# A change to a kernel

A Trainium2 kernel in Tile for eight cores. Each change is traced through the code before it is run; then its result is given, and at the end why.

## The inputs

From the reference program:

~~~python
D_MODEL = 1024
BATCH = 1
SEQ = 256
DEPTH = 2
HEAD_DIM = 64
N_HEADS_GDN = 6
N_HEADS_DSW = 6
N_HEADS_SB = 4
D_GDN = N_HEADS_GDN * HEAD_DIM
D_DSW = N_HEADS_DSW * HEAD_DIM
D_SB = N_HEADS_SB * HEAD_DIM
D_MIX = D_GDN + D_DSW + D_SB
CONV_WIDTH = 4
GDN_CHUNK = 64
DSW_CONFIGS = ((128, 1), (512, 4), (2048, 16))
SB_BLOCK = 128
D_FF = 2816
N_EXPERTS = 8
TOP_K = 2
MOE_D_FF = 3584
PLE_DIM = 256
N_DENSE = (DEPTH + 1) // 2
N_MOE = DEPTH // 2
RMS_EPS = 1e-6
IN_SPLITS = (D_GDN,) * 4 + (N_HEADS_GDN,) * 2 + (D_DSW,) * 3 + (D_SB,) * 3
D_IN = 4 * D_GDN + 2 * N_HEADS_GDN + 3 * D_DSW + 3 * D_SB
kernel_name = 'hybrid_gdn_dilated_stickbreaking_moe'
F32 = jnp.float32
_drawn_inputs = setup_float32
def setup_float32(seed: int = 0) -> dict:
    key = jax.random.key(0)
    ks = jax.random.split(key, 24)
    def nrm(k, shape, scale):
        return scale * jax.random.normal(k, shape, F32)
    dt = jnp.exp(jax.random.uniform(ks[6], (DEPTH, N_HEADS_GDN), F32, math.log(1e-3), math.log(1e-1)))
    return {
        'x': nrm(ks[0], (BATCH, SEQ, D_MODEL), 1.0),
        'p': nrm(ks[1], (DEPTH, BATCH, SEQ, PLE_DIM), 1.0),
        'attn_norm_w': 1.0 + nrm(ks[2], (DEPTH, D_MODEL), 0.02),
        'w_in': nrm(ks[3], (DEPTH, D_MODEL, D_IN), D_MODEL ** -0.5),
        'conv_w': nrm(ks[4], (DEPTH, CONV_WIDTH, 3 * D_GDN), CONV_WIDTH ** -0.5),
        'a_log': jnp.log(jax.random.uniform(ks[5], (DEPTH, N_HEADS_GDN), F32, 1.0, 16.0)),
        'dt_bias': dt + jnp.log(-jnp.expm1(-dt)),
        'gdn_norm_w': 1.0 + nrm(ks[7], (DEPTH, HEAD_DIM), 0.02),
        'dsw_norm_w': 1.0 + nrm(ks[8], (DEPTH, HEAD_DIM), 0.02),
        'sb_norm_w': 1.0 + nrm(ks[9], (DEPTH, HEAD_DIM), 0.02),
        'w_out': nrm(ks[10], (DEPTH, D_MIX, D_MODEL), D_MIX ** -0.5),
        'ffn_norm_w': 1.0 + nrm(ks[11], (DEPTH, D_MODEL), 0.02),
        'ffn_w1': nrm(ks[12], (N_DENSE, D_MODEL, D_FF), D_MODEL ** -0.5),
        'ffn_w3': nrm(ks[13], (N_DENSE, D_MODEL, D_FF), D_MODEL ** -0.5),
        'ffn_w2': nrm(ks[14], (N_DENSE, D_FF, D_MODEL), D_FF ** -0.5),
        'router_w': nrm(ks[15], (N_MOE, D_MODEL, N_EXPERTS), D_MODEL ** -0.5),
        'moe_w1': nrm(ks[16], (N_MOE, N_EXPERTS, D_MODEL, MOE_D_FF), D_MODEL ** -0.5),
        'moe_w3': nrm(ks[17], (N_MOE, N_EXPERTS, D_MODEL, MOE_D_FF), D_MODEL ** -0.5),
        'moe_w2': nrm(ks[18], (N_MOE, N_EXPERTS, MOE_D_FF, D_MODEL), MOE_D_FF ** -0.5),
        'ple_proj': nrm(ks[19], (DEPTH, PLE_DIM, D_MODEL), PLE_DIM ** -0.5),
        'ple_norm_w': 1.0 + nrm(ks[20], (DEPTH, D_MODEL), 0.02),
        'ple_gate': nrm(ks[21], (DEPTH, D_MODEL, D_MODEL), D_MODEL ** -0.5),
        'final_norm_w': 1.0 + nrm(ks[22], (D_MODEL,), 0.02),
    }
def setup_float32(seed=0):
    import zlib
    import numpy as np
    out = dict(_drawn_inputs(seed))
    spreads = {}
    factors = {'gdn_norm_w': 18.714,
     'dsw_norm_w': 8.245,
     'sb_norm_w': 9.881,
     'ple_norm_w': 200.0,
     'final_norm_w': 22.621,
     'ffn_norm_w': 4.719}
    for name, (base, spread) in spreads.items():
        noise = np.random.default_rng([zlib.crc32(name.encode()), seed]).standard_normal(out[name].shape)
        drawn = base * np.exp(spread * noise) if base else spread * noise
        out[name] = jnp.asarray(drawn.astype(out[name].dtype))
    for name, factor in factors.items():
        out[name] = (out[name] * factor).astype(out[name].dtype)
    return out
def setup_inputs():
    return {k: jnp.asarray(v).astype(jnp.bfloat16) for k, v in setup_float32(0).items()}
~~~

## The kernel

This version passes the check below. Parts that the changes do not touch are left out, as marked.

~~~python
import numpy as np
import ml_dtypes
import concourse.bass as bass
from concourse import mybir
from concourse.kernels.custom_comms import mesh
F32 = mybir.dt.float32
BF = mybir.dt.bfloat16
H = mybir.dt.float16
AF = mybir.ActivationFunctionType
ALU = mybir.AluOpType
AX = mybir.AxisListType
RG = [list(range(8))]
C8 = ("core_a", "core_b", "hbm")
EPS = 1e-6
NEG = -1e30
NW = 9
def input_shard_spec():
    return {
        "w_out": (None, None, C8),
        "ffn_w1": (None, None, C8),
        "ffn_w3": (None, None, C8),
        "ffn_w2": (None, C8, None),
# ... lines 23 to 63 left out
def _bf_table():
# ... lines 65 to 70 left out
    dn[0:64] = 1.0 / 64
    lo = float(np.float32(ml_dtypes.bfloat16(EPS / 64)))
    if lo > EPS / 64:
        lo = float(np.float32(ml_dtypes.bfloat16(lo * (1 - 2.0**-8))))
    hi = float(np.float32(ml_dtypes.bfloat16(lo * (1 + 2.0**-7))))
    k = int(round((EPS - 64 * lo) / (hi - lo)))
    dn[64 : 64 + k] = hi
    dn[64 + k : 128] = lo
    parts += [i[:, None] < i[None, :], np.tile(i, (128, 1)), dn, np.where(i[:, None] >= i[None, :], -1.0, 0.0), -np.ones((128, 128))]
    return np.concatenate([np.asarray(p, np.float32) for p in parts], 1).astype(ml_dtypes.bfloat16)
def kernel(tc, ins, outs):
# ... lines 82 to 90 left out
    )
    V, S, T, G = nc.vector, nc.scalar, nc.tensor, nc.gpsimd
    pid = nc.sync.partition_id()
    h6 = nc.sync.snap(pid % 6)
    h4 = nc.sync.snap(pid // 2)
    vpid = nc.vector.partition_id()
    vh6 = nc.vector.snap(vpid % 6)
    wpool = tc.alloc_tile_pool(name="wpool", bufs=1)
    cpool = tc.alloc_tile_pool(name="cpool", bufs=1)
    lpool = tc.alloc_tile_pool(name="lpool", bufs=1)
    ppool = tc.alloc_tile_pool(name="ppool", bufs=1, space=bass.MemoryType.PSUM)
    pbufs = {"pb": 2, "pg": 3, "pd": 1, "pe": 2}
    pcyc = [0]
    def P(dt=F32, tag=None):
        if tag is None:
            tag = ("pb", "pg", "pe", "pd", "pg", "pb", "pe", "pg")[pcyc[0] % 8]
            pcyc[0] += 1
        return ppool.tile([128, 512 if dt == F32 else 1024], dt, name=tag, tag=tag, bufs=pbufs[tag])
    keep = {"idb", "ident_t", "idh", "col", "eps", "hT", "pg1", "pe1", "rw_b", "rw", "cfe", "sel8"}
    def ct(shape, dt, name, tag=None):
        pool = cpool if name in keep else lpool
        return pool.tile(shape, dt, name=name, tag=tag or name)
    S.preload_act_table_set("natural_log_exp_and_others")
    def wunit(pool, name):
        return pool.tile([128, 4096], BF, name=name, tag="wu", bufs=NW)
    xr = wunit(wpool, "xr")[:, 0:2048].rearrange("p (t d) -> p t d", t=2)
    ident_t = ct([128, 256], BF, "ident_t")
    arow = ct([8, 128], BF, "arow")
    nc.sync.dma_start(out=xr[:, 0], in_=ins["x"][0, 0:128, :])
    nc.scalar.dma_start(out=ident_t[:], in_=idb_d[:, 0:256])
    nc.scalar.dma_start(out=xr[:, 1], in_=ins["x"][0, 128:256, :])
    nc.scalar.dma_start(out=arow[:], in_=ins["attn_norm_w"][0].rearrange("(k p) -> k p", k=8))
    ident_b, ones_b = ident_t[:, 0:128], ident_t[:, 128:256]
    x_sb = ct([128, 2, 128], BF, "x_sb")
    nrow = ct([6, 128], BF, "nrow")
    idb = ct([128, 1600], BF, "idb")
    ident2_b, o64_b, m16_b, mL16_b, mL32_b, stri_b, iota_b = (
        idb[:, 256:512], idb[:, 512:640], idb[:, 640:768], idb[:, 768:896], idb[:, 896:1024], idb[:, 1024:1152], idb[:, 1152:1280],
    )
    dswn_b, sbtri_b, neg1_b = idb[:, 1280:1344], idb[:, 1344:1472], idb[:, 1472:1600]
    idh = ct([128, 128], H, "idh")
    V.tensor_copy(idh[:], ident_b)
    crow = ct([8, 192], BF, "crow")
    hrow = ct([4, 128], BF, "hrow")
# ... lines 135 to 138 left out
    def after(d, ins):
        tc.add_manual_dep(d.ins, ins.ins.name, mybir.DependencyInfo(mybir.DependencyClass.Sync, mybir.DependencyReason.DATA), reason="order")
    def order(a, b):
        tc.add_manual_dep(a.ins, b.ins.name, mybir.DependencyInfo(mybir.DependencyClass.NoSync, mybir.DependencyReason.SCHED_ONLY), reason="order")
    def ld(o_, i_, gate=None):
        d = nc.sync.dma_start(out=o_, in_=i_)
        if len(chain) >= 4:
            after(d, chain[-4])
        if gate is not None:
            after(d, gate)
        chain.append(d)
    def load_win(l, dma):
        w = ct([128, 8, 642], BF, f"w_in{l}", "w_in")
        wab = ct([128, 8, 12], BF, f"wab{l}", "wab")
        gsec = w_in[l, :, 0:1536].rearrange("(k p) (s h c) -> p k s h c", p=128, s=4, h=6)
        dsec = w_in[l, :, 1548:2700].rearrange("(k p) (s h c) -> p k s h c", p=128, s=3, h=6)
        ssec = w_in[l, :, 2700:3468].rearrange("(k p) (s h c) -> p k s h c", p=128, s=3, h=4)
        def g_(s_, d_):
            dma(w[:, :, d_ : d_ + 64], gsec[:, :, s_, bass.ds(h6, 1), :].rearrange("p k h c -> p k (h c)"))
        def a_(s_):
            o_ = 256 + 128 * s_
            dma(w[:, :, o_ : o_ + 64], dsec[:, :, s_, bass.ds(h6, 1), :].rearrange("p k h c -> p k (h c)"))
            dma(w[:, :, o_ + 64 : o_ + 128], ssec[:, :, s_, bass.ds(h4, 1), :].rearrange("p k h c -> p k (h c)"))
        g_(1, 0)
        g_(2, 64)
        dma(wab[:], w_in[l, :, 1536:1548].rearrange("(k p) c -> p k c", p=128))
        a_(2)
        if l == 0:
            ld(idb[:], idb_d[:])
        g_(0, 128)
        g_(3, 192)
        if l == 0:
            ld(cfe[:], cf_d[:, 0 : ne * 128])
            ld(cfl[:], cf_d[:, ne * 128 :])
        a_(0)
        a_(1)
        w_sb.append(w)
        wab_sb.append(wab)
    ne = 1
    cfe = ct([128, ne * 128], F32, "cfe")
    cfl = ct([128, cf_np.shape[1] - ne * 128], F32, "cfl")
    C = {n: (cfe[:, 128 * j : 128 * j + 128] if j < ne else cfl[:, 128 * (j - ne) : 128 * (j - ne) + 128]) for j, n in enumerate(names)}
# ... lines 181 to 203 left out
    nc.sync.dma_start(out=sbm_sb[:], in_=sbm_d[bass.ds(pid, 1)].rearrange("o p f -> (o p) f"))
    sel8 = ct([128, 8], F32, "sel8")
    hT = ct([128, 256], F32, "hT")
    col = ct([128, 24], F32, "col")
    V.memset(col[:], 0.0)
    V.memset(col[64:128, 18:19], 1.0)
    V.memset(col[64:128, 22:23], 1.0)
    colhf = ct([128, 8], F32, "colhf")
    nega = ct([128, 2], F32, "nega")
    def small_cols():
        psc = P(BF, "pd")
        T.transpose(psc[:, 0:8], crow[:, 64:192], ident_b[0:8, 0:8])
        T.transpose(psc[0:64, 8:16], crow[:, 0:64], ident_b[0:8, 0:8])
        order(V.tensor_copy(col[:, 7:15], psc[:, 0:8]), evac[0])
        order(V.tensor_copy(col[0:64, 15:23], psc[0:64, 8:16]), evac[0])
        colhf_copy = V.tensor_copy(colhf[:, 4:8], colh[:, 4:8])
        S.activation(nega[:], colhf[:, 4:6], AF.Exp)
        V.tensor_scalar_mul(nega[:], nega[:], -1.0)
        for l in range(2):
            d = ct([128, 8, 128], BF, f"diag{l}")
            for b in range(2):
                for j in range(4):
                    c_ = 7 + 8 * b + 4 * l + j
                    m = (V, G)[l].tensor_scalar_mul(d[:, 4 * b + j, :], ident_b, col[:, c_ : c_ + 1])
                    if l == 0:
                        order(colhf_copy, m)
            diag.append(d)
    def norm_cols():
        psc = P(BF, "pg")
        T.transpose(psc[:, 0:4], hrow[:], ident_b[0:4, 0:4])
        T.transpose(psc[:, 4:10], nrow[:], ident_b[0:6, 0:6])
        for t in range(2):
            T.transpose(psc[:, 128 + t * 128 : 256 + t * 128], x_sb[:, t, :], ident_b)
        V.tensor_copy(colhf[:, 0:4], psc[:, 0:4])
        V.tensor_scalar_mul(col[:, 1:7], psc[:, 4:10], 2.0**-5)
        V.tensor_copy(hT[:], psc[:, 128:384])
    diag = []
    eps = ct([128, 3], F32, "eps")
    V.memset(eps[:, 0:1], EPS)
    V.memset(eps[:, 1:2], 64 * EPS * EPS)
    V.memset(eps[:, 2:3], EPS * 2.0**-10)
    wo_a, wo_b, pg, pp_, pr = [], [], [], [], []
    def load_wo(l, gate=None):
        a = ct([128, 6, 128], BF, f"wo_a{l}")
        b = ct([64, 4, 128], BF, f"wo_b{l}")
        wo = ins["w_out"][l]
        ld(a[64:128], wo[0:384].rearrange("(r p) d -> p r d", p=64), gate)
        ld(a[0:64], wo[384:768].rearrange("(r p) d -> p r d", p=64), gate)
        ld(b[:], wo[768:1024].rearrange("(r p) d -> p r d", p=64), gate)
        wo_a.append(a)
        wo_b.append(b)
    def load_ple(l, gate=None):
        g = ct([128, 8, 128], BF, f"pg{l}")
        ld(g[:], ins["ple_gate"][l].rearrange("(k p) d -> p k d", p=128), gate)
        pg.append(g)
        w = ct([128, 2, 128], BF, f"pp{l}")
        ld(w[:], ins["ple_proj"][l].rearrange("(k p) d -> p k d", p=128), gate)
        pp_.append(w)
        r = ct([128, 2, 256], BF, f"pr{l}")
        ld(r[:], ins["p"][l, 0].rearrange("(t p) d -> p t d", p=128), gate)
        pr.append(r)
    w1f = wunit(wpool, "w1f")[:, 0:2816].rearrange("p (k f) -> p k f", k=8)
    w3f = wunit(wpool, "w3f")[:, 0:2816].rearrange("p (k f) -> p k f", k=8)
    w2f = wunit(wpool, "w2f")[:, 0:3072].rearrange("p (j d) -> p j d", j=3)
    mq = {}
    def load_unit(j, pool, gate=None):
        for n in ("moe_w1", "moe_w3"):
            if (n, j) in mq:
                continue
            m = wunit(pool, f"{n}_{j}")[:].rearrange("p (k f) -> p k f", k=8)
            mq[n, j] = m
            for kh in range(2):
                ld(
                    m[:, kh * 4 : kh * 4 + 4, :],
                    ins[n][0, 0, kh * 512 : kh * 512 + 512, j * 512 : j * 512 + 512].rearrange("(k p) f -> p k f", p=128),
                    gate,
                )
            if len(mq) == limit[0] and pool is wpool:
                break
    limit = [2]
# ... lines 284 to 287 left out
    ld(w2f[0:96, 2], ins["ffn_w2"][0, 256:352])
    load_ple(0)
    load_unit(0, wpool)
    apool = tc.alloc_tile_pool(name="apool", bufs=1)
    phase = [0]
    alias = {
        0: {"snd": "big", "rcv": "big", "allh": "big", "orecv": "big", "fa": "f512", "pgv": "fe", "pT": "fe", "dn": "fe"},
        1: {"snd": "big", "rcv": "big", "allh": "big", "fin": "me", "ye": "me", "mhid": "mhid", "xs": "big", "hsq": "f256", "hwf": "f256", "pgv": "f256", "Pr": "Pr"},
    }
    nbuf = {0: {"big": 3, "f512": 2, "fe": 2}, 1: {"big": 2, "me": 2, "f256": 4}}
    def at(shape, dt, tag, bufs=None):
        name = tag
        tag = alias[phase[0]].get(tag, tag)
        bufs = nbuf[phase[0]].get(tag, bufs)
        return apool.tile(shape, dt, name=name, tag=tag, bufs=bufs or 1)
    pe_sb = [None, None]
    def ple_front(l):
        pst = P(BF)
        for t in range(2):
            for k in range(2):
                T.transpose(pst[:, k * 256 + t * 128 : k * 256 + t * 128 + 128], pr[l][:, t, k * 128 : k * 128 + 128], ident_b)
        pT = at([128, 2, 256], BF, "pT")
        V.tensor_copy(pT[:].rearrange("p k t -> p (k t)"), pst[:, 0:512])
        psp = P()
        for k in range(2):
            T.matmul(psp[:, 0:256], lhsT=pp_[l][:, k, :], rhs=pT[:, k, :], start=(k == 0), stop=(k == 1))
        pe = ct([128, 256], F32, f"pe{l}")
        S.copy(pe[:], psp[:, 0:256])
        pe_sb[l] = pe
    def gather(wcol, router=False, tokmajor=False, src=None):
        nx = 18 if router else 2
        moved = src is not None
        src = src if moved else hT[:]
        hw32 = at([128, 128], F32, "hw")
        stat = at([128, nx], F32, "stat", 2)
        hw = hw32[:].bitcast(H)
        hsq = at([128, 256], BF, "hsq")
        S.activation(hsq[:], src, AF.Square)
        if tokmajor:
            h16 = at([128, 256], H, "h16")
            V.tensor_scalar_mul(h16[:], src, wcol)
            pst_ = P(H)
            for t in range(2):
                T.transpose(pst_[:, t * 128 : t * 128 + 128], h16[:, t * 128 : t * 128 + 128], idh[:])
            V.tensor_copy(hw[:, 0:256], pst_[:, 0:256])
        else:
            V.tensor_scalar_mul(hw[:, 0:256], src, wcol)
        if router:
            hwf = at([128, 256], F32, "hwf")
            V.tensor_scalar_mul(hwf[:], src, wcol)
        pss = P()
        for t in range(2):
            T.matmul(pss[:, t * 9 : t * 9 + 1], lhsT=hsq[:, t * 128 : t * 128 + 128], rhs=ones_b[:, 0:1], start=True, stop=True)
            if router:
                T.matmul(pss[:, t * 9 + 1 : t * 9 + 9], lhsT=hwf[:, t * 128 : t * 128 + 128], rhs=rw[:, 0:8], start=True, stop=True)
        S.copy(stat[:].rearrange("p (t c) -> p t c", t=2), pss[:, 0:18].rearrange("p (t c) -> p t c", t=2)[:, :, 0 : nx // 2])
        if moved:
            V.tensor_copy(hT[:], src)
        all32 = at([128, 8, 128], F32, "allh")
        allst = at([128, 8, nx], F32, "allst", 2)
        with tc.collective(replica_groups=RG, shared_outs=[all32[:], allst[:]], sems=2) as cc:
            s0, s1 = cc.sems
            n0 = cc.remote_dma_broadcast_einops(all32[:], hw32[:], remote_sem=s0, repeat="R p f -> S p R f")
            n1 = cc.remote_dma_broadcast_einops(allst[:], stat[:], remote_sem=s1, repeat="R p f -> S p R f")
            cc.wait_inc(s0, n0, acquire=[all32[:]])
            cc.wait_inc(s1, n1, acquire=[allst[:]])
        warm(hw[:, 0:256], 11)
        ss = at([128, nx], F32, "ss", 2)
        gate[0] = V.tensor_reduce(ss[:], allst[:].rearrange("p r c -> p c r"), axis=AX.X, op=ALU.add)
        return all32[:].bitcast(H), ss
    def warm(rhs, n):
        ps = P()
        for _ in range(n):
            T.matmul(ps[:, 0:256], lhsT=ident_b, rhs=rhs, start=True, stop=True)
    gate = [None]
    def rstd_from(dst, ps_ap, e=0, scale=1.0):
        p, b0 = ps_ap.shape[0], ps_ap.base_partition()
        S.activation(dst, ps_ap, AF.Ln, bias=eps[b0 : b0 + p, e : e + 1], scale=scale)
        S.activation(dst, dst, AF.Exp, scale=-0.5)
    def rstd_col(ss_ap):
        r = at([128, 2], F32, "rcol", 2)
        rstd_from(r[:], ss_ap, e=2, scale=2.0**-20)
        return r
    def rstd_bc(rcol):
        r16 = at([128, 2], H, "r16", 2)
        V.tensor_copy(r16[:], rcol[:])
        ps = P(tag="pg") if phase[0] == 0 else P()
        for t in range(2):
            T.matmul(ps[:, t * 128 : t * 128 + 128], lhsT=r16[:, t : t + 1].to_broadcast([128, 128]), rhs=ident_b, start=True, stop=True)
        r = at([128, 256], F32, "rstd")
        S.copy(r[:], ps[:, 0:256])
        return r
    def table(after, name):
        d = S.preload_act_table_set(name)
        tc.add_manual_dep(
            d.ins, after.ins.name,
            mybir.DependencyInfo(mybir.DependencyClass.NoSync, mybir.DependencyReason.SCHED_ONLY), reason="table",
        )
    def sigmoid(ap):
        S.activation(ap, ap, AF.Exp, scale=-1.0)
        S.activation(ap, ap, AF.Ln, bias=1.0)
        S.activation(ap, ap, AF.Exp, scale=-1.0)
    def bcast(ap2, n):
        return ap2.unsqueeze(1).to_broadcast([ap2.shape[0], n, ap2.shape[1]])
    def mixer(l, allh, st):
        w, wab_raw = w_sb[l], wab_sb[l]
        psA = [P(tag="pb"), P(tag="pb")]
        vab = P(tag="pd")
        psB = P(tag="pe")
        def proj(ps, o_, c_):
            for k in range(8):
                pm = T.matmul(ps[:, o_ : o_ + 256], lhsT=w[:, k, c_ : c_ + 128], rhs=allh[:, k, 0:256], start=(k == 0), stop=(k == 7))
                if l == 0 and c_:
                    order(pm, conv_op[0])
        rcol = rstd_col(st[:])
        rbc = rstd_bc(rcol)
        proj(psA[0], 0, 0)
        xin = at([128, 2, 260], H, "xin")
# ... lines 406 to 410 left out
        def conv_silu(b, sv):
            xin_op.append(V.tensor_tensor(xin[:, b, 4:260], psA[b][:, 0:256], rbc[:], op=ALU.mult))
            pc = P(tag="pg")
            for j in range(4):
                cm = T.matmul(pc[:, 0:256], lhsT=diag[l][:, 4 * b + j, :], rhs=xin[:, b, 1 + j : 257 + j], start=(j == 0), stop=(j == 3))
            conv_op.append(cm)
            sg = at([128, 256], F32, "sg", 2)
            V.tensor_scalar_max(sg[:], pc[:, 0:256], -40.0)
            sigmoid(sg[:])
            V.tensor_mul(sv, pc[:, 0:256], sg[:])
        qf = at([128, 256], H, "qf")
# ... lines 422 to 424 left out
        def attn_evac():
            V.scalar_tensor_tensor(qf[0:64], in0=psB[0:64, 0:256], scalar=0.125, in1=rbc[0:64, :], op0=ALU.mult, op1=ALU.mult)
            V.tensor_tensor(qf[64:128], psB[64:128, 0:256], rbc[64:128, :], op=ALU.mult)
            V.tensor_tensor(kf[:], psB[:, 256:512], rbc[:], op=ALU.mult)
            V.memset(vaug[:, :, 64:128], 1.0)
            for t in range(2):
                V.tensor_scalar_mul(vaug[:, t, 0:64], vab[:, t * 256 : t * 256 + 64], rcol[:, t : t + 1])
                V.tensor_scalar_mul(svt[:, t, :], vab[:, t * 256 + 64 : t * 256 + 128], rcol[:, t : t + 1])
        conv_silu(0, kvb[:])
        for j in range(2):
# ... lines 435 to 444 left out
        for t in range(2):
            V.tensor_scalar_mul(ab[:, t, :], vab[:, t * 256 + 128 : t * 256 + 130], rcol[:, t : t + 1])
        av = at([128, 2], F32, "av")
        V.tensor_scalar_add(av[:], ab[:, :, 0], colhf[:, 6 + l : 7 + l])
        am = at([128, 2], F32, "am")
        V.scalar_tensor_tensor(am[:], in0=av[:], scalar=-1.0, in1=av[:], op0=ALU.mult, op1=ALU.min)
        S.activation(am[:], am[:], AF.Exp)
        S.activation(am[:], am[:], AF.Ln, bias=1.0)
        gv = at([128, 2], F32, "gv")
        V.scalar_tensor_tensor(gv[:], in0=av[:], scalar=0.0, in1=am[:], op0=ALU.max, op1=ALU.add)
        V.tensor_scalar_mul(gv[:], gv[:], nega[:, l : l + 1])
        lb = at([128, 2], F32, "lb")
        V.tensor_scalar_max(lb[:], ab[:, :, 1], -40.0)
        S.activation(lb[:], lb[:], AF.Exp, scale=-1.0)
        S.activation(lb[:], lb[:], AF.Ln, bias=1.0)
        be = at([128, 2], F32, "be")
        S.activation(be[:], lb[:], AF.Exp, scale=-1.0)
        psk = P(tag="pg")
        for t in range(2):
            ts_ = slice(t * 128, t * 128 + 128)
            T.matmul(psk[:, ts_], lhsT=kvb[0:64, ts_], rhs=kvb[0:64, ts_], start=True, stop=True)
        sq = at([64, 256], BF, "sq")
        S.activation(sq[:], kvb[0:64], AF.Square)
        psn = P(tag="pg")
        for t in range(2):
            T.matmul(psn[:, t : t + 1], lhsT=sq[:, t * 128 : t * 128 + 128], rhs=ones_b[0:64, 0:1], start=True, stop=True)
        hl = at([128, 2], F32, "hl")
        S.activation(hl[:], psn[:, 0:2], AF.Ln, bias=eps[:, 0:1])
        V.tensor_scalar_mul(hl[:], hl[:], 0.5)
        psR = P(tag="pg")
# ... lines 475 to 480 left out
        dS = at([128, 2, 128], F32, "dS")
        V.scalar_tensor_tensor(dS[:], in0=psR[:, 0:256].rearrange("p (t i) -> p t i", t=2), scalar=-1.0, in1=bcast(C["maskS"], 2), op0=ALU.mult, op1=ALU.add)
        gc = at([128, 4], F32, "gc")
        V.tensor_copy(gc[:], psG[:, 256:260])
# ... lines 485 to 492 left out
        def two(ap):
            return ap.rearrange("p (t i) -> p t i", t=2)
        def mm2(ps, lhs, rhs, **kw):
            for t in range(2):
                T.matmul(ps[:, t * 128 : t * 128 + 128], lhsT=lhs[:, t, :], rhs=rhs[:, t, :], **kw)
        Nb = at([128, 2, 128], H, "Nb")
        V.scalar_tensor_tensor(Nb[:], in0=two(psk[:, 0:256]), scalar=-1.0, in1=dS[:], op0=ALU.mult, op1=ALU.mult)
        Dn = at([128, 2, 128], H, "Dn", 2)
        V.tensor_tensor(Dn[:], Nb[:], bcast(m16_b, 2), op=ALU.mult)
        psN = P(H, "pg")
        for t in range(2):
            T.transpose(psN[:, t * 128 : t * 128 + 128], Dn[:, t, :], idh[:])
        DnT = at([128, 2, 128], H, "DnT", 2)
        S.copy(DnT[:].rearrange("p t i -> p (t i)"), psN[:, 0:256])
        X = at([128, 2, 128], H, "X", 2)
        V.tensor_tensor(X[:], Dn[:], two(ident2_b), op=ALU.add)
        conv_silu(1, qz[:])
        L16 = at([128, 2, 128], H, "L16")
        UL = at([128, 2, 256], H, "UL")
        G.tensor_tensor(L16[:], Nb[:], bcast(mL16_b, 2), op=ALU.mult)
        G.tensor_tensor(UL[:, :, 128:256], Nb[:], bcast(mL32_b, 2), op=ALU.mult)
        def flat(ap):
            return ap[:].rearrange("p t i -> p (t i)")
        def square(Dn, DnT, both):
# ... lines 517 to 524 left out
            if both:
                n = at([128, 2, 128], H, "Dn", 2)
                S.copy(flat(n), ps1[:, 0:256])
            return n, nT
        psXT = P(tag="pb")
        def product(X, DnT, last):
            for t in range(2):
                T.matmul(psXT[:, t * 128 : t * 128 + 128], lhsT=X[:, t, :], rhs=DnT[:, t, :], start=False, stop=(last and t == 1))
            if last:
                return None
            psX = P(tag="pg")
            T.matmul(psX[:, 0:256], lhsT=ident_b, rhs=flat(X), start=True, stop=False)
            for t in range(2):
                T.matmul(psX[:, t * 128 : t * 128 + 128], lhsT=DnT[:, t, :], rhs=X[:, t, :], start=False, stop=(t == 1))
            X = at([128, 2, 128], H, "X", 2)
            S.copy(flat(X), psX[:, 0:256])
            return X
# ... lines 542 to 545 left out
        X = product(X, D2T, False)
        _, D8T = square(D4, D4T, False)
        X = product(X, D4T, False)
        product(X, D8T, True)
        XT = at([128, 2, 128], H, "XT")
# ... lines 551 to 581 left out
        E = at([128, 2, 512], H, "E")
# ... lines 583 to 597 left out
        for t in range(2):
            pE = P(tag="pg")
            T.matmul(pE[:, 0:128], lhsT=ident_b, rhs=E2[:, t, 128:256], start=True, stop=False)
            T.matmul(pE[:, 0:128], lhsT=E2[:, t, 0:128], rhs=E2[:, t, 128:256], start=False, stop=True)
            (V.tensor_copy, S.copy)[t](uw[:, t, :], pE[:, 0:128])
        proj(psB, 0, 256)
        proj(psB, 256, 384)
# ... lines 605 to 610 left out
        qk = at([128, 2, 128], H, "qk")
        V.tensor_tensor(qk[:], two(psq[:, 0:256]), dT[:], op=ALU.mult)
        if l == 0:
            norm_cols()
        osq = at([128, 256], BF, "osq")
        S.activation(osq[0:64, :], qz[0:64, :], AF.Square, scale=64 * EPS**0.5)
        pqe = P(tag="pg")
        for t in range(2):
# ... lines 619 to 630 left out
        A = at([64, 2, 64], H, "A")
        for n in (1, 2):
            V.scalar_tensor_tensor(A[:, n - 1, :], in0=ident_b[0:64, 0:64], scalar=egb[:, n * 64 + 63 : n * 64 + 64], in1=psab[0:64, 128 + n * 64 : 192 + n * 64], op0=ALU.mult, op1=ALU.subtract)
        Bs = at([64, 128], F32, "Bs")
        S.copy(Bs[:], psab[0:64, 64:192])
        for n in (1, 2):
            pss = P(tag="pg")
            T.matmul(pss[0:64, 0:64], lhsT=A[:, n - 1, :], rhs=Sb[0:64, n - 1, :], start=True, stop=True)
            V.tensor_tensor(Sb[0:64, n, :], pss[0:64, 0:64], Bs[:, n * 64 - 64 : n * 64], op=ALU.add)
        pso = P(tag="pb")
        for t in range(2):
# ... lines 642 to 645 left out
        osend = at([128, 384], H, "osend")
        S.activation(osq[64:128, :], pso[64:128, 0:256], AF.Square)
        psr = P(tag="pg")
        T.matmul(psr[64:128, 0:256], lhsT=o64_b[:, 0:64], rhs=osq[:], start=True, stop=True)
        on = at([128, 256], F32, "on")
        rstd_from(on[64:128, :], psr[64:128, 0:256], e=1)
        og = at([128, 256], F32, "og")
        V.scalar_tensor_tensor(og[64:128, :], in0=pso[64:128, 0:256], scalar=colhf[64:128, l : l + 1], in1=qz[64:128, :], op0=ALU.mult, op1=ALU.mult)
        V.tensor_tensor(osend[64:128, 0:256], on[64:128, :], og[64:128, :], op=ALU.mult)
        qs = at([128, 128], H, "qs")
        V.tensor_scalar_mul(qs[64:128, :], qf[64:128, 0:128], core_sb[64:128, 512:513])
        V.scalar_tensor_tensor(qs[64:128, :], in0=qf[64:128, 128:256], scalar=core_sb[64:128, 513:514], in1=qs[64:128, :], op0=ALU.mult, op1=ALU.add)
        pz = P(tag="pe")
        T.matmul(pz[:, 0:256], lhsT=ident_b, rhs=sbm_sb[:], start=True, stop=False)
        for t in range(2):
            T.matmul(pz[:, t * 128 : t * 128 + 128], lhsT=kf[64:128, t * 128 : t * 128 + 128], rhs=qs[64:128, :], start=False, stop=(t == 1))
        sa = at([128, 256], F32, "sa")
        S.activation(sa[:], pz[:, 0:256], AF.Abs)
        S.activation(sa[:], sa[:], AF.Exp, scale=-1.0)
        S.activation(sa[:], sa[:], AF.Ln, bias=1.0)
        sp = at([128, 256], H, "sp")
        V.scalar_tensor_tensor(sp[:], in0=pz[:, 0:256], scalar=0.0, in1=sa[:], op0=ALU.max, op1=ALU.add)
        pz2 = P(tag="pe")
        T.matmul(pz2[:, 0:256], lhsT=ident_b, rhs=sbm_sb[:], start=True, stop=False)
        for t in range(2):
# ... lines 671 to 674 left out
        S.activation(aT[:], pz2[:, 0:256], AF.Exp)
        psb = P(tag="pe")
        for t in range(2):
            T.matmul(psb[0:64, 0:128], lhsT=svt[:, t, :], rhs=aT[:, t * 128 : t * 128 + 128], start=(t == 0), stop=(t == 1))
        bsq = at([64, 128], BF, "bsq")
        S.activation(bsq[:], psb[0:64, 0:128], AF.Square)
        pbr = P(tag="pe")
        T.matmul(pbr[0:64, 0:128], lhsT=o64_b[0:64, 0:64], rhs=bsq[:], start=True, stop=True)
        bn = at([64, 128], F32, "bn")
        rstd_from(bn[:], pbr[0:64, 0:128])
        V.scalar_tensor_tensor(osend[0:64, 256:384], in0=psb[0:64, 0:128], scalar=colhf[0:64, 2 + l : 3 + l], in1=bn[:], op0=ALU.mult, op1=ALU.mult)
        V.memset(osend[64:128, 256:384], 0.0)
        pr_ = at([128, 2, 256], H, "prob")
        nm = at([128, 2], F32, "nm")
        pd = P(tag="pd")
        for t in range(2):
            n = 128 + 128 * t
            T.matmul(pd[:, t * 256 : t * 256 + n], lhsT=qf[0:64, t * 128 : t * 128 + 128], rhs=kf[0:64, 0:n], start=True, stop=True)
            sc = at([128, 2, 256], F32, "sc")
            V.tensor_tensor(sc[:, t, 0:n], pd[:, t * 256 : t * 256 + n], core_sb[:, t * 256 : t * 256 + n], op=ALU.add)
            V.tensor_reduce(nm[:, t : t + 1], sc[:, t, 0:n], axis=AX.X, op=ALU.max, negate=True)
            S.activation(pr_[:, t, 0:n], sc[:, t, 0:n], AF.Exp, bias=nm[:, t : t + 1])
        ppt = P(H, "pd")
        T.transpose(ppt[:, 0:128], pr_[:, 0, 0:128], idh[:])
        T.transpose(ppt[:, 128:256], pr_[:, 1, 0:128], idh[:])
        T.transpose(ppt[:, 256:384], pr_[:, 1, 128:256], idh[:])
        pT_ = at([128, 384], H, "probT")
        V.tensor_copy(pT_[:], ppt[:, 0:384])
# ... lines 703 to 705 left out
        dsq = at([128, 256], BF, "dsq")
        S.activation(dsq[:], pod[:, 0:256], AF.Square)
        pdr = P(tag="pe")
        T.matmul(pdr[0:64, 0:256], lhsT=dswn_b, rhs=dsq[:], start=True, stop=True)
        dn = at([64, 256], F32, "dn")
        S.activation(dn[:], pdr[0:64, 0:256], AF.Ln)
        S.activation(dn[:], dn[:], AF.Exp, scale=-0.5)
        V.scalar_tensor_tensor(osend[0:64, 0:256], in0=pod[0:64, 0:256], scalar=colhf[0:64, l : l + 1], in1=dn[:], op0=ALU.mult, op1=ALU.mult)
        po = P(tag="pb")
        T.matmul(po[:, 0:256], lhsT=C["ident"], rhs=hT[:], start=True, stop=False)
        warm(osend[:, 0:256], 14)
        orecv = at([128, 8, 384], H, "orecv")
# ... lines 718 to 723 left out
    def alltoall_add(parts):
        snd = at([128, 8, 256], H, "snd")
        for j, ps in enumerate(parts):
            dst = snd[:, 2 * j : 2 * j + 2, :].rearrange("p a t -> p (a t)")
            if j % 2 == 0:
                V.tensor_copy(dst, ps[:])
            else:
                S.copy(dst, ps[:])
        rcv = at([128, 8, 256], H, "rcv")
        mesh.tile_mesh_alltoall_device(tc, rcv[:], snd[:], replica_groups=RG)
        ps = P()
        T.matmul(ps[:, 0:256], lhsT=C["ident"], rhs=hT[:], start=True, stop=False)
        warm(snd[:, 6, :], 8)
        for r in range(8):
            T.matmul(ps[:, 0:256], lhsT=ident_b, rhs=rcv[:, r, :], start=False, stop=(r == 7))
        return ps[:, 0:256]
    def ffn(allh, st):
        ffs = [(0, 128), (128, 128), (256, 96)]
        rs = None
        hid = at([128, 3, 256], H, "hid")
        pss = []
        for (f0, fn) in ffs:
            ps = P()
            for (wt, o_) in ((w1f, 0), (w3f, 256)):
                for k in range(8):
                    T.matmul(ps[0:fn, o_ : o_ + 256], lhsT=wt[:, k, f0 : f0 + fn], rhs=allh[:, k, 0:256], start=(k == 0), stop=(k == 7))
            pss.append(ps)
            if rs is None:
                rs = rstd_bc(rstd_col(st[:]))
        for j, (f0, fn) in enumerate(ffs):
            a = at([128, 512], F32, "fa", 2)
            V.tensor_tensor(a[0:fn].rearrange("p (b t) -> p b t", b=2), pss[j][0:fn].rearrange("p (b t) -> p b t", b=2), bcast(rs[0:fn, 0:256], 2), op=ALU.mult)
            e = at([128, 256], F32, "fe", 2)
            last = S.activation(e[0:fn], a[0:fn, 0:256], AF.Silu)
            V.tensor_mul(hid[0:fn, j, :], e[0:fn], a[0:fn, 256:512])
        table(last, "natural_log_exp_and_others")
        parts = []
        for mp in range(4):
            ps = P()
            for m in (2 * mp, 2 * mp + 1):
                for j, (f0, fn) in enumerate(ffs):
                    T.matmul(ps[:, (m % 2) * 256 : (m % 2) * 256 + 256], lhsT=w2f[0:fn, j, m * 128 : m * 128 + 128], rhs=hid[0:fn, j, :], start=(j == 0), stop=(j == 2))
            parts.append(ps)
        return alltoall_add(parts)
    def ple(l, src):
        allh, st = gather(col[:, 4 + l : 5 + l], src=src)
        pgt = P()
        for k in range(8):
            T.matmul(pgt[:, 0:256], lhsT=pg[l][:, k, :], rhs=allh[:, k, 0:256], start=(k == 0), stop=(k == 7))
        rs = rstd_bc(rstd_col(st[:]))
        if l == 0:
            warm(allh[:, 0, 0:256], 30)
        g = at([128, 256], F32, "pgv")
        V.tensor_tensor(g[:], pgt[:, 0:256], rs[:, 0:256], op=ALU.mult)
        V.tensor_scalar_max(g[:], g[:], -40.0)
        sigmoid(g[:])
        V.tensor_mul(g[:], g[:], pe_sb[l][:])
        V.tensor_add(hT[:], hT[:], g[:])
    def moe(m2, allh, st):
        st = st[:].rearrange("p (t c) -> p t c", t=2)
        rcol = rstd_col(st[:, :, 0])
        warm(allh[:, 0, 0:256], 20)
        lg = at([128, 2, 8], F32, "lg")
        mx = at([128, 2, 8], F32, "mx")
        mine = at([128, 2, 8], F32, "mine")
        my = at([128, 2], F32, "my")
        for t in range(2):
            V.tensor_scalar_mul(lg[:, t, :], st[:, t, 1:9], rcol[:, t : t + 1])
            V.max(mx[:, t, :], lg[:, t, :])
        V.tensor_tensor(mine[:], lg[:], bcast(sel8[:], 2), op=ALU.mult)
        V.tensor_reduce(my[:], mine[:], axis=AX.X, op=ALU.add)
        msk = at([128, 2], H, "msk")
        V.tensor_tensor(msk[:], my[:], mx[:, :, 1], op=ALU.is_ge)
        pp2 = P()
        T.matmul(pp2[:, 0:1], lhsT=stri_b, rhs=msk[:, 0:1], start=True, stop=True)
        T.matmul(pp2[:, 1:2], lhsT=stri_b, rhs=msk[:, 1:2], start=True, stop=False)
        T.matmul(pp2[:, 1:2], lhsT=ones_b, rhs=msk[:, 0:1], start=False, stop=True)
        mr = at([128, 2], F32, "mr")
        V.tensor_mul(mr[:], rcol[:], msk[:])
        pos = at([128, 2], F32, "pos")
        V.tensor_copy(pos[:], pp2[:, 0:2])
        Pr = at([128, 2, 128], H, "Pr")
        for t in range(2):
            V.tensor_scalar(Pr[:, t, :], iota_b, pos[:, t : t + 1], mr[:, t : t + 1], op0=ALU.is_equal, op1=ALU.mult)
        d1 = at([128, 2, 2], F32, "d1")
        V.tensor_sub(d1[:, :, 0], my[:], mx[:, :, 0])
        V.tensor_sub(d1[:, :, 1], mx[:, :, 1], mx[:, :, 0])
        table(S.activation(d1[:], d1[:], AF.Exp), "silu_and_others")
        xs = at([128, 8, 128], H, "xs")
        for b in range(2):
            px = P()
            for r in range(4):
                R = 4 * b + r
# ... lines 817 to 819 left out
            if b == 0:
                V.tensor_copy(dst, px[:])
            else:
                S.copy(dst, px[:])
        den = at([128, 2], F32, "den")
        V.tensor_scalar_add(den[:], d1[:, :, 1], 1.0)
# ... lines 826 to 830 left out
        for t in range(2):
            V.tensor_scalar(Pg[:, t, :], iota_b, pos[:, t : t + 1], gt[:, t : t + 1], op0=ALU.is_equal, op1=ALU.mult)
        ppt = P(H)
        for t in range(2):
            T.transpose(ppt[:, t * 128 : t * 128 + 128], Pg[:, t, :], idh[:])
        PT = at([128, 256], H, "PT")
        S.copy(PT[:], ppt[:, 0:256])
        hid = at([128, 28, 128], H, "mhid")
        for j in range(7):
            p1, p3 = P(), P()
            for (ps_, n) in ((p1, "moe_w1"), (p3, "moe_w3")):
                for k in range(8):
                    T.matmul(ps_[:], lhsT=xs[:, k, :], rhs=mq[n, j][:, k, :], start=(k == 0), stop=(k == 7))
            e = at([128, 512], F32, "me", 2)
            last = S.activation(e[:], p1[:], AF.Silu)
            hb = at([128, 512], H, "hb", 2)
            V.tensor_tensor(hb[:], p3[:], e[:], op=ALU.mult)
            pt = P(H)
            for f in range(4):
                T.transpose(pt[:, f * 128 : f * 128 + 128], hb[:, f * 128 : f * 128 + 128], idh[:])
            (S.copy if j % 2 else V.tensor_copy)(hid[:, 4 * j : 4 * j + 4, :].rearrange("p f c -> p (f c)"), pt[:, 0:512])
        table(last, "natural_log_exp_and_others")
        pa, pb_ = P(), P()
        for f in range(28):
            for (ps_, o_) in ((pa, 0), (pb_, 512)):
                T.matmul(ps_[:], lhsT=hid[:, f, :], rhs=m2[f // 4][:, f % 4, o_ : o_ + 512], start=(f == 0), stop=(f == 27))
        ye = at([128, 1024], H, "ye")
        V.tensor_copy(ye[:, 0:512], pa[:])
        S.copy(ye[:, 512:1024], pb_[:])
        parts = []
        for mp in range(4):
            ps_ = P()
            for m in (2 * mp, 2 * mp + 1):
                T.matmul(ps_[:, (m % 2) * 256 : (m % 2) * 256 + 256], lhsT=ye[:, m * 128 : m * 128 + 128], rhs=PT[:], start=True, stop=True)
            parts.append(ps_)
        return alltoall_add(parts)
    def first():
        acol = ct([128, 8], F32, "acol")
        psc = P(BF, "pd")
        T.transpose(psc[:, 0:8], arow[:], ident_b[0:8, 0:8])
        V.tensor_scalar_mul(acol[:], psc[:, 0:8], 2.0**-5)
        all32 = at([128, 8, 128], F32, "allh")
        allh = all32[:].bitcast(H)
        ss = at([128, 2], F32, "ss", 2)
        junk = at([128, 1024], BF, "rcv")
        ps = [P(BF, "pe"), P(BF, "pe")]
        for t in range(2):
            S.activation(junk[:], xr[:, t], AF.Square, accum_out=ss[:, t : t + 1])
            for k in range(8):
                o_ = (k % 4) * 256 + t * 128
                T.transpose(ps[k // 4][:, o_ : o_ + 128], xr[:, t, k * 128 : k * 128 + 128], ident_b)
        for k in range(8):
            o_ = (k % 4) * 256
            evac[0] = V.tensor_scalar_mul(allh[:, k, 0:256], ps[k // 4][:, o_ : o_ + 256], acol[:, k : k + 1])
        return allh, ss
    evac = [None]
    allh, st = first()
    small_cols()
    h_ps = mixer(0, allh, st)
    ple_front(0)
    allh, st = gather(col[:, 2:3], src=h_ps)
    load_win(1, lambda o_, i_: ld(o_, i_, gate[0]))
    load_wo(1, gate[0])
    load_ple(1, gate[0])
    rw_b = ct([128, 16], BF, "rw_b")
    V.memset(rw_b[:], 0.0)
    ld(rw_b[:, 0:8], ins["router_w"][0], gate[0])
    rw = ct([128, 16], F32, "rw")
    G.tensor_copy(rw[:], rw_b[:])
    h_ps = ffn(allh, st)
    V.tensor_copy(sel8[:], core_sb[:, 514:522])
    ple(0, h_ps)
    allh, st = gather(col[:, 1:2])
    ple_front(1)
    limit[0] = NW
    for j in range((NW + 1) // 2):
        load_unit(j, wpool, gate[0])
    h_ps = mixer(1, allh, st)
    apool.release()
    lpool.release()
    phase[0] = 1
    apool = tc.alloc_tile_pool(name="apool2", bufs=1, reuse_waits="tile")
    NW2 = 14 - NW + 7
    def wunit(pool, name):
        return pool.tile([128, 4096], BF, name=name, tag="wu", bufs=NW2 if pool is apool else NW)
    moe_in = gather(col[:, 3:4], router=True, tokmajor=True, src=h_ps)
    for j in range(NW // 2, 7):
        load_unit(j, apool, gate[0])
    m2 = []
    for j in range(7):
        m = wunit(apool, f"m2_{j}")[:].rearrange("p (k d) -> p k d", k=4)
        for kh in range(2):
            ld(m[:, 2 * kh : 2 * kh + 2, :], ins["moe_w2"][0, 0, 512 * j + 256 * kh : 512 * j + 256 * kh + 256, :].rearrange("(k p) d -> p k d", p=128), gate[0])
        m2.append(m)
    ple(1, moe(m2, *moe_in))
    allh, st = gather(col[:, 6:7], tokmajor=True)
    rc = rstd_col(st[:])
    for t in range(2):
        o = at([128, 8, 128], BF, "fin", 2)
# ... lines 930 to 934 left out
~~~

## The check

Each version is built for the chip and then run in the instruction-level simulator with its race detector on. The run must end, and the outputs must be finite and agree with the reference within bounds. A version can fail by a data race, a semaphore race, a deadlock, NaN or inf, wrong values, a read of memory that it has not written, or a refusal by the build. The simulator fills memory that was never written with NaN and refuses most reads of bytes that still belong to an earlier tile. Tile gives a tile its slot at its first write; tiles of one tag take their slots in the order in which the code first writes them, while other ready work may be reordered; a deadlock over slots is found when the kernel is built. The race detector takes semaphore waits and drains, with what follows from them, as order. Queue order serves between TensorE's matmuls and transposes, except in the row-tile case below; on another engine it does not order a compute instruction's write after an earlier compute instruction's read, whatever the distance. It also counts as data races, when nothing orders them, two engines on one PSUM bank and 32-partition quadrant, reads included; two matmuls from different row tiles of one tiling mode into one bank and quadrant; and two Pool instructions in which different Q7 cores both read or both write the same 16 partitions, the cores being counted from each operand's start partition. A wait on an engine's compute instruction covers its earlier compute instructions. Most reads of SBUF or PSUM bytes last written under another tensor's name are refused, padding included.

## Change 1, to the kernel above

~~~diff
--- before.py
+++ after.py
@@ -312,7 +312,7 @@
         for k in range(2):
             T.matmul(psp[:, 0:256], lhsT=pp_[l][:, k, :], rhs=pT[:, k, :], start=(k == 0), stop=(k == 1))
         pe = ct([128, 256], F32, f"pe{l}")
-        S.copy(pe[:], psp[:, 0:256])
+        S.activation(pe[:], psp[:, 0:256], AF.Copy, scale=0.5)
         pe_sb[l] = pe
     def gather(wcol, router=False, tokmajor=False, src=None):
         nx = 18 if router else 2
@@ -322,7 +322,6 @@
         stat = at([128, nx], F32, "stat", 2)
         hw = hw32[:].bitcast(H)
         hsq = at([128, 256], BF, "hsq")
-        S.activation(hsq[:], src, AF.Square)
         if tokmajor:
             h16 = at([128, 256], H, "h16")
             V.tensor_scalar_mul(h16[:], src, wcol)
@@ -332,6 +331,10 @@
             V.tensor_copy(hw[:, 0:256], pst_[:, 0:256])
         else:
             V.tensor_scalar_mul(hw[:, 0:256], src, wcol)
+        last = S.activation(hsq[:], src, AF.Square, scale=2.0**-10)
+        if tbl[0]:
+            table(last, "natural_log_exp_and_others")
+            tbl[0] = False
         if router:
             hwf = at([128, 256], F32, "hwf")
             V.tensor_scalar_mul(hwf[:], src, wcol)
@@ -360,17 +363,21 @@
         for _ in range(n):
             T.matmul(ps[:, 0:256], lhsT=ident_b, rhs=rhs, start=True, stop=True)
     gate = [None]
+    tbl = [False]
     def rstd_from(dst, ps_ap, e=0, scale=1.0):
         p, b0 = ps_ap.shape[0], ps_ap.base_partition()
         S.activation(dst, ps_ap, AF.Ln, bias=eps[b0 : b0 + p, e : e + 1], scale=scale)
         S.activation(dst, dst, AF.Exp, scale=-0.5)
     def rstd_col(ss_ap):
         r = at([128, 2], F32, "rcol", 2)
-        rstd_from(r[:], ss_ap, e=2, scale=2.0**-20)
+        rstd_from(r[:], ss_ap, e=2)
         return r
-    def rstd_bc(rcol):
+    def rstd_bc(rcol, ss=None):
         r16 = at([128, 2], H, "r16", 2)
-        V.tensor_copy(r16[:], rcol[:])
+        if ss is None:
+            V.tensor_copy(r16[:], rcol[:])
+        else:
+            G.tensor_scalar(r16[:], ss, EPS * 2.0**-10, -0.5, op0=ALU.add, op1=ALU.pow)
         ps = P(tag="pg") if phase[0] == 0 else P()
         for t in range(2):
             T.matmul(ps[:, t * 128 : t * 128 + 128], lhsT=r16[:, t : t + 1].to_broadcast([128, 128]), rhs=ident_b, start=True, stop=True)
@@ -756,7 +763,6 @@
             e = at([128, 256], F32, "fe", 2)
             last = S.activation(e[0:fn], a[0:fn, 0:256], AF.Silu)
             V.tensor_mul(hid[0:fn, j, :], e[0:fn], a[0:fn, 256:512])
-        table(last, "natural_log_exp_and_others")
         parts = []
         for mp in range(4):
             ps = P()
@@ -770,15 +776,15 @@
         pgt = P()
         for k in range(8):
             T.matmul(pgt[:, 0:256], lhsT=pg[l][:, k, :], rhs=allh[:, k, 0:256], start=(k == 0), stop=(k == 7))
-        rs = rstd_bc(rstd_col(st[:]))
+        rs = rstd_bc(None, st[:])
         if l == 0:
             warm(allh[:, 0, 0:256], 30)
         g = at([128, 256], F32, "pgv")
         V.tensor_tensor(g[:], pgt[:, 0:256], rs[:, 0:256], op=ALU.mult)
-        V.tensor_scalar_max(g[:], g[:], -40.0)
-        sigmoid(g[:])
-        V.tensor_mul(g[:], g[:], pe_sb[l][:])
+        S.activation(g[:], g[:], AF.Tanh, scale=0.5)
+        V.scalar_tensor_tensor(g[:], in0=g[:], scalar=1.0, in1=pe_sb[l][:], op0=ALU.add, op1=ALU.mult)
         V.tensor_add(hT[:], hT[:], g[:])
+        tbl[0] = True
     def moe(m2, allh, st):
         st = st[:].rearrange("p (t c) -> p t c", t=2)
         rcol = rstd_col(st[:, :, 0])
@@ -849,7 +855,6 @@
             for f in range(4):
                 T.transpose(pt[:, f * 128 : f * 128 + 128], hb[:, f * 128 : f * 128 + 128], idh[:])
             (S.copy if j % 2 else V.tensor_copy)(hid[:, 4 * j : 4 * j + 4, :].rearrange("p f c -> p (f c)"), pt[:, 0:512])
-        table(last, "natural_log_exp_and_others")
         pa, pb_ = P(), P()
         for f in range(28):
             for (ps_, o_) in ((pa, 0), (pb_, 512)):
@@ -875,7 +880,7 @@
         junk = at([128, 1024], BF, "rcv")
         ps = [P(BF, "pe"), P(BF, "pe")]
         for t in range(2):
-            S.activation(junk[:], xr[:, t], AF.Square, accum_out=ss[:, t : t + 1])
+            S.activation(junk[:], xr[:, t], AF.Square, scale=2.0**-10, accum_out=ss[:, t : t + 1])
             for k in range(8):
                 o_ = (k % 4) * 256 + t * 128
                 T.transpose(ps[k // 4][:, o_ : o_ + 128], xr[:, t, k * 128 : k * 128 + 128], ident_b)
@@ -891,7 +896,6 @@
     allh, st = gather(col[:, 2:3], src=h_ps)
     load_win(1, lambda o_, i_: ld(o_, i_, gate[0]))
     load_wo(1, gate[0])
-    load_ple(1, gate[0])
     rw_b = ct([128, 16], BF, "rw_b")
     V.memset(rw_b[:], 0.0)
     ld(rw_b[:, 0:8], ins["router_w"][0], gate[0])
@@ -901,11 +905,12 @@
     V.tensor_copy(sel8[:], core_sb[:, 514:522])
     ple(0, h_ps)
     allh, st = gather(col[:, 1:2])
-    ple_front(1)
+    load_ple(1, gate[0])
     limit[0] = NW
     for j in range((NW + 1) // 2):
         load_unit(j, wpool, gate[0])
     h_ps = mixer(1, allh, st)
+    ple_front(1)
     apool.release()
     lpool.release()
     phase[0] = 1
~~~

### Trace

**Step 1, the hunks in order.**
- `ple_front`: `pe` is written by `S.activation(..., AF.Copy, scale=0.5)` from PSUM `psp`.
- `gather`: the Square into `hsq` moves below the `hw` writes, takes `scale=2.0**-10`, and may be followed by a table preload under `tbl[0]`.
- New name `tbl`; `rstd_col` drops `scale=2.0**-20`.
- `rstd_bc` gets `ss=None`; with `ss`, `r16` is written by a Pool `tensor_scalar` (add, then pow).
- `ffn` and `moe` lose the preload after the last Silu.
- `ple`: `rstd_bc(None, st[:])`; Tanh plus `scalar_tensor_tensor` replace the clamp, sigmoid and multiply; `tbl[0] = True` at the end.
- `first`: the Square gets the same scale.
- `load_ple(1, ...)` moves after the third gather; `ple_front(1)` moves after `mixer(1)`.

**Step 2, the halving and the tanh.** Is the gate still the same function? sigmoid(x) = (1 + tanh(x/2)) / 2. The code forms `AF.Tanh, scale=0.5`, then (g + 1) · pe, with pe holding half its old value. The only printed reader of `pe_sb` is that line in `ple`, so the half is applied once, for l=0 and for l=1. An ACTIVATE computes func(scale·in + bias), and ScalarE may read PSUM and write fp32 to SBUF. The removed clamp at -40 protected an Exp; tanh saturates to ±1, so nothing overflows. In the new stt, `g` and `pe` both start at partition 0, so both SBUF inputs share a quadrant. The values agree.

**Step 3, the 2^-20 scale.** Does every producer of the statistic now carry it? Square of 2^-10·x is 2^-20·x². There are two producers: `gather` (through `hsq`, `pss`, `stat`, `allst`, `ss`) and `first` (through `accum_out`). Consumers: `rstd_col` in `mixer`, `ffn`, `moe` (on `st[:, :, 0]`) and the final norm, plus the new Pool operation. The old argument was ss·2^-20 + EPS·2^-10; the new one is ss' + `eps[:, 2:3]`, where `V.memset(eps[:, 2:3], EPS * 2.0**-10)`. These are equal. A power-of-two factor does not change bf16 rounding, and 2^-20 times ordinary squares is far from bf16's lower end. The router columns `stat[1:9]` come from `hwf`, which is unscaled as before. No consumer is left with a doubled or missing factor.

**Step 4, the Pool operation.** `G.tensor_scalar(r16[:], ss, EPS * 2.0**-10, -0.5, op0=ALU.add, op1=ALU.pow)`. Is each operand reachable? `ss` is the [128,2] F32 SBUF tile written by `V.tensor_reduce`; `r16` is SBUF fp16 [128,2]. No PSUM is involved, which the Trainium skill's GPSIMD page requires. The scalars are immediates. Result: ((mean + EPS)·2^-10)^-0.5 = 32/sqrt(mean + EPS), in fp16 range and what `rcol` held. The sum is positive, so no NaN arises. Whether pow is offered on Pool the Trainium skill does not say; no printed rule refuses it, so this stays a residual risk.
32 is narrowed The bytes go to the Vector and Tensor engines only through waits made from the tile accesses.

**Step 5, the moved Square.** In a `src=h_ps` gather, VectorE now reads the PSUM bank first (`hw` or `h16`), then ScalarE, then VectorE again (`hwf`, and `V.tensor_copy(hT[:], src)`). Could reads from two engines meet in one bank? All are accesses of one tile; same-bank pairs of two engines on a tensor are serialized, in whichever order they are written. The slot order: `hsq` still precedes `hwf` in tag `f256` (four slots); `hw` and `h16` have their own tags. `pss` reads `hsq` afterwards, so nothing unwritten is read.

**Step 6, the table sets.** Is an Ln or Exp reached with a stale set? After ffn's Silus come copies, then in `ple(0)` a Square with `tbl[0]` False, two copies and Tanh. No Ln is used, since Pool makes `r16`. Then `tbl[0] = True`, and the next gather preloads the natural-log set after its Square, ahead of mixer(1)'s Ln. The flag clears; the moe gather has it False. moe's Silus, `ple(1)`'s Tanh, and the last gather's preload before `rc` repeat the pattern. `tbl` is defined before the first `gather` call. Even where a preload lands elsewhere, the back end puts a load before an activation that needs one, as the Trainium skill's ScalarE page says.

**Step 7, the late loads.** `load_ple(1, gate[0])` now follows the third gather, so its gate is that gather's `tensor_reduce`. Readers: `ple_front(1)` (`pr[1]`, `pp_[1]`) and `ple(1)` (`pg[1]`), all later in the code; the lists get index 1 before use. The `chain[-4]` waits point backwards in program order only: wo, router, ple, then units. The gate depends on no load of this group, so no cycle forms.

**Step 8, PSUM slots around `ple_front(1)`.** By the visible returns, `h_ps` is the `pb` tile `po`, alive until `V.tensor_copy(hT[:], src)`. Counting the visible untagged calls from 0: mixer(0) takes 0, ple_front(0) 1–2, gather 3–4, ffn 5–7, parts 8–11, alltoall_add 12–13, ple(0) 14–17, the third gather 18–19. Formerly ple_front(1) had 20–21 and the mixer's warm 22; now warm has 20 (`pg`), `pst` 21 (`pb`), `psp` 22 (`pe`). From 23 on the tags are unchanged: `pst_` in `pg`, `pss` 24 in `pb`.
Can `pst` and `pss` starve beside `po`? `pb` has two slots. `pst` uses the second and ends at the copy to `pT`, which depends on nothing in gather. `pss` then takes that one. If it had to take `po`'s, the readers of `po` (h16, Square, hwf, hT copy) do not depend on `pss` either. No circular wait appears. The mixer lines after `orecv` are left out and could shift the count, but the same independence holds for any shift.

**Step 9, SBUF lifetimes.** `pT` uses tag `fe` in phase 0, since `phase[0] = 1` is set later; the mixer's `dn` in `fe` ends at its `osend` write. `pr1` and `pp1` are in `lpool`, and their readers are emitted before `lpool.release()`; `apool2` has `reuse_waits="tile"`, so overlaying writes follow those readers. `pe1` and `pg1` are in `keep`, hence in `cpool`, and survive until `ple(1)`. No tile grows.

**Step 10, weighing.** No fault follows from the printed lines. The riskiest new access is `ple_front(1)` reading `pr1`/`pp1` just before the release; it is closed by its place ahead of `lpool.release()` and by `reuse_waits="tile"`. Less certain are Pool's pow and the left-out mixer tail. The forecast is that the version passes.

Verdict before the run: it passes the check (chance of passing: 79 in 100).

### Result

The version was refused by the build.

~~~text
AssertionError: tensor_scalar on nc.gpsimd: op0=add and op1=pow must each be one of bypass, add, subtract, mult, max, min, is_equal, is_gt, is_ge, is_le, is_lt, the Pool engine's TENSOR_SCALAR op set (neuron-cc: NCC_IXCG966 "Instruction engine check failed (Pool)"; a bit-vector op pair is a Vector-engine-only form there, NCC_IBIR766). not_equal and the bit-vector ops run on nc.vector.tensor_scalar; divide, pow, mod and abs_max on neither engine's tensor_scalar
~~~

## Trying a fix

The message refuses the one line that the change added to `rstd_bc`: `G.tensor_scalar(r16[:], ss, EPS * 2.0**-10, -0.5, op0=ALU.add, op1=ALU.pow)`. Its op0=add is allowed; op1=pow is outside Pool's set, the point that step 4 left open. Moving the line to `V` fails too, because the message bars pow in both engines' `tensor_scalar`. Both `ple` calls reach this line, and no other printed line uses pow. A repair has to supply (ss + EPS·2^-10)^-0.5 without Ln or Exp, so that the run from Silu to Tanh keeps its table set. VectorE can do so: view the sum's bits as int32, form 1597463007 - bits/2 for a first guess, then take two Newton steps. The sum overwrites `ss`, which has no later reader in `ple`; the two `rcol` slots hold the rest.

~~~diff
--- before.py
+++ after.py
@@ -378,5 +378,15 @@
             V.tensor_copy(r16[:], rcol[:])
         else:
-            G.tensor_scalar(r16[:], ss, EPS * 2.0**-10, -0.5, op0=ALU.add, op1=ALU.pow)
+            y = at([128, 2], F32, "rcol", 2)
+            n = at([128, 2], F32, "rcol", 2)
+            V.tensor_scalar_add(ss, ss, EPS * 2.0**-10)
+            V.tensor_copy(y[:], ss.bitcast(mybir.dt.int32))
+            V.tensor_scalar(y[:], y[:], -0.5, 1597463007.0, op0=ALU.mult, op1=ALU.add)
+            V.tensor_copy(n[:].bitcast(mybir.dt.int32), y[:])
+            for _ in range(2):
+                V.tensor_mul(y[:], n[:], n[:])
+                V.scalar_tensor_tensor(y[:], in0=y[:], scalar=-0.5, in1=ss, op0=ALU.mult, op1=ALU.mult)
+                V.scalar_tensor_tensor(n[:], in0=y[:], scalar=1.5, in1=n[:], op0=ALU.add, op1=ALU.mult)
+            V.tensor_copy(r16[:], n[:])
         ps = P(tag="pg") if phase[0] == 0 else P()
         for t in range(2):
~~~

No pow remains. Rounding the int32 view to fp32 costs the guess at most a few dozen units of its bit pattern, and two Newton steps leave a relative error near 5e-6, far below fp16's step. The sum is positive. No tag or byte is added, and earlier `rcol` readers end without needing the new tiles. The new risks are the int32 casts through a bitcast view, and a later fault hidden by this build refusal, in the moved loads or tables. Chance of passing: 80 in 100.

The patched version passed the check.

The run confirms that the build takes the patched `rstd_bc` and that the values stay within bounds; it was not run on a chip. The patch cures the fault for the check and adds no order beyond its data dependences. It gives up the change's use of Pool: eleven VectorE instructions replace one Pool instruction, and `ss` is overwritten. The integer guess and the reuse of `rcol` passed together with the rest, so neither is proven alone.

## Why change 1 failed

The deciding rule comes from the message: both ops of a Pool `tensor_scalar` must belong to the set that the engine offers for that instruction form; the message objects to the op, not to a shape, a dtype or the value of an immediate. The call is refused while the kernel is being built, first reached through `ple(0, h_ps)`. Before the change `rstd_bc` filled `r16` only by an fp16 copy of a value already formed by `AF.Ln` and `AF.Exp`, so no pow was asked of any engine; callers that give no `ss` still take that branch.

On a chip. The build refuses this version, so no program exists and nothing reaches a chip.

The trace in hindsight. Step 4 stood on the faulty line and let it through. It checked memory, partitions and range, then wrote "no printed rule refuses it, so this stays a residual risk". That treated the lack of a refusing rule as near-permission, although nothing had shown that Pool takes pow. The printed code offered a warning, though no proof: the printed lines before the change nowhere use `ALU.pow`, and the printed reciprocal roots are made by `AF.Ln` and `AF.Exp`, so the pair of engine and op had no precedent. The message lists Pool's op set for this form; someone who knew it could have named the fault from the one line. The step's list of Pool neighbours also leaves out `(V, G)[l].tensor_scalar_mul` in `small_cols`, which starts at partition 0 too and plays no part in the refusal. Step 10 ranked `ple_front(1)` before the release as the riskiest access and named pow only among the less certain points, with 79 for a pass; its forecast of a pass was wrong.

Step 8 says "By the visible returns, `h_ps` is the `pb` tile `po`", but the mixer's return is among the lines left out; the printed lines that start `po` from `hT` only make this likely. Its slot counts hold for the visible calls, as the step itself says. The algebra of steps 2 and 3 agrees with the patched version, which passed and keeps those lines, except the Pool operation that step 3 counts among the consumers.

To carry over. When a change puts an ALU op on an engine's `tensor_scalar`, check both op0 and op1 against that engine's op set for that instruction form; where the op is missing, build the value from ops that this or another engine is known to take, as the patched version does on VectorE with mult, add and casts.
